# A change to a kernel

A Trainium2 kernel in Tile. Each change is traced through the code before it is run; then its result is given, and at the end why.

## The inputs

From the reference program:

~~~python
D_MODEL = 1024
BATCH = 1
SEQ = 512
DEPTH = 2
N_A = DEPTH // 2
N_B = DEPTH - N_A
CONV_WIDTH = 31
N_HEADS = 8
HEAD_DIM = 64
V_DIM = 2 * HEAD_DIM
QK_WIDTH = 2 * N_HEADS * HEAD_DIM
V_WIDTH = N_HEADS * V_DIM
N_BUCKETS = 32
MAX_DISTANCE = 128
Q_BLOCK = 128
N_EXPERTS = 16
N_GROUPS = 4
EXPERTS_PER_GROUP = N_EXPERTS // N_GROUPS
TOP_K = 2
D_EXPERT = 512
ALPHA = (2.0 * DEPTH) ** 0.25
BETA = (8.0 * DEPTH) ** -0.25
LN_EPS = 1e-5
kernel_name = "yoco_conformer_diffattn_grouped_moe"
_drawn_inputs = setup_inputs
def setup_inputs(seed: int = 0) -> dict:
    key = jax.random.key(seed)
    ks = jax.random.split(key, 32)
    nrm = jax.random.normal
    D, f32 = D_MODEL, jnp.float32
    w_kv_k = nrm(ks[9], (D, QK_WIDTH), f32) * D ** -0.5
    w_kv_v = nrm(ks[10], (D, V_WIDTH), f32) * D ** -0.5 * BETA
    return {
        "x": nrm(ks[0], (BATCH, SEQ, D), f32),
        "a_w_pw1": nrm(ks[1], (N_A, D, 2 * D), f32) * D ** -0.5,
        "a_b_pw1": 0.02 * nrm(ks[2], (N_A, 2 * D), f32),
        "a_w_dw": nrm(ks[3], (N_A, CONV_WIDTH, D), f32) * CONV_WIDTH ** -0.5,
        "a_b_dw": 0.02 * nrm(ks[4], (N_A, D), f32),
        "a_ln_g": 1.0 + 0.02 * nrm(ks[5], (N_A, D), f32),
        "a_ln_b": 0.02 * nrm(ks[6], (N_A, D), f32),
        "a_w_pw2": nrm(ks[7], (N_A, D, D), f32) * D ** -0.5 * BETA,
        "a_b_pw2": 0.02 * nrm(ks[8], (N_A, D), f32),
        "w_kv": jnp.concatenate([w_kv_k, w_kv_v], axis=1),
        "b_w_q": nrm(ks[11], (N_B, D, QK_WIDTH), f32) * D ** -0.5,
        "b_lambda": 0.1 * nrm(ks[12], (N_B, 4, HEAD_DIM), f32),
        "b_subln_g": 1.0 + 0.02 * nrm(ks[13], (N_B, V_DIM), f32),
        "b_w_o": nrm(ks[14], (N_B, V_WIDTH, D), f32) * V_WIDTH ** -0.5 * BETA,
        "rel_bias": 0.5 * nrm(ks[15], (N_BUCKETS, N_HEADS), f32),
        "ln_mix_g": 1.0 + 0.02 * nrm(ks[16], (DEPTH, D), f32),
        "ln_mix_b": 0.02 * nrm(ks[17], (DEPTH, D), f32),
        "ln_ffn_g": 1.0 + 0.02 * nrm(ks[18], (DEPTH, D), f32),
        "ln_ffn_b": 0.02 * nrm(ks[19], (DEPTH, D), f32),
        "router_w": nrm(ks[20], (D, N_EXPERTS), f32) * D ** -0.5,
        "router_bias": 0.01 * nrm(ks[21], (N_EXPERTS,), f32),
        "moe_w_gate": nrm(ks[22], (DEPTH, N_EXPERTS, D, D_EXPERT), f32) * D ** -0.5,
        "moe_w_up": nrm(ks[23], (DEPTH, N_EXPERTS, D, D_EXPERT), f32) * D ** -0.5,
        "moe_w_down": nrm(ks[24], (DEPTH, N_EXPERTS, D_EXPERT, D), f32) * D_EXPERT ** -0.5 * BETA,
    }
def setup_inputs(seed=0):
    import zlib
    import numpy as np
    out = dict(_drawn_inputs(seed))
    spreads = {}
    factors = {'a_b_pw1': 3.638, 'b_subln_g': 4.482}
    for name, (base, spread) in spreads.items():
        noise = np.random.default_rng([zlib.crc32(name.encode()), seed]).standard_normal(out[name].shape)
        drawn = base * np.exp(spread * noise) if base else spread * noise
        out[name] = __import__('jax').numpy.asarray(drawn.astype(out[name].dtype))
    for name, factor in factors.items():
        out[name] = (out[name] * factor).astype(out[name].dtype)
    return out
~~~

## The kernel

This version passes the check below. Parts that the changes do not touch are left out, as marked.

~~~python
import itertools
import math
from contextlib import ExitStack
import numpy as np
import concourse.bass as bass
import concourse.tile as tile
from concourse import mybir
from concourse._compat import with_exitstack
F32 = mybir.dt.float32
F32R = mybir.dt.float32r
F16 = mybir.dt.float16
I32 = mybir.dt.int32
# ... lines 13 to 15 left out
AX = mybir.AxisListType
PSUM = bass.MemoryType.PSUM
DRAM = bass.MemoryType.DRAM
P = 128
D = 1024
T = 512
NT = T // P
KC = D // P
TAPS = 31
HEADS = 8
E = 16
NG = 4
F = 512
EPS = 1e-5
ALPHA = 4.0 ** 0.25
# ... lines 31 to 37 stand in the diff
SEG_ORDER = (1, 4, 3, 0, 7, 5, 2, 6)
CV_BANKS = (4, 5, 6)
PE_BANKS = (0, 1, 2, 3)
STAT_BANKS = (2, 3, 7)
W1_LOW = 'VVGVGVVGVVVVVVVV'
HL_LOW = 'G'
W2_SLOT = (2, 3, 0, 1)
W2_LOW = 'VGGVGVGV'
LN_LOW = 'VVGGVVGG'
# ... lines 47 to 60 stand in the diff
    p = np.arange(P)
    c[:, C_ID:C_ID + P] = np.eye(P)
    c[:, C_TRI:C_TRI + P] = (p[:, None] < p[None, :])
    c[:, C_IOTA:C_IOTA + P] = p[None, :] + 1
    c[:, C_TID:C_TID + NT] = p[:, None] + P * np.arange(NT)[None, :]
    q = np.arange(4)
# ... lines 67 to 72 stand in the diff
    large = 16 + (np.log(nf / 16) / math.log(8.0) * 16).astype(np.int32)
    bucket = np.where(n < 16, n, np.minimum(large, 31))
    oh = np.zeros((33, L_REL), np.float32)
# ... lines 76 to 86 left out
    def add(self, eng, cost, fn, reads=(), writes=(), prio=0):
        i = len(self.todo)
        after = set()
# ... lines 90 to 126 left out
        self.tiles = tiles
# ... lines 128 to 139 left out
        self.buf, self.at = buf, 0
    def tile(self, shape):
        n = math.prod(shape[1:])
        v = self.buf[0:shape[0], self.at:self.at + n]
        self.at += n
        return v.rearrange("p (a b) -> p a b", b=shape[2]) if len(shape) == 3 else v
@with_exitstack
def trunk(ctx: ExitStack, tc, x, a_w_pw1, a_b_pw1, a_w_dw, a_b_dw, a_ln_g, a_ln_b, a_w_pw2, a_b_pw2,
# ... lines 148 to 151 left out
    V, A, G, S, PE = nc.vector, nc.scalar, nc.gpsimd, nc.sync, nc.tensor
    uid = [0]
    def nm(s):
        uid[0] += 1
        return f"{s}_{uid[0]}"
    cp = ctx.enter_context(tc.tile_pool(name="cp", bufs=1))
    ring = ctx.enter_context(tc.tile_pool(name="ring", bufs=1, reuse_waits="tile"))
# ... lines 159 to 167 left out
    dr = ctx.enter_context(tc.tile_pool(name="dr", bufs=1, space=DRAM))
    def pbank(tag, shape):
        p, n = psum[tag]
        return p.tile(shape, F32, tag=tag, name=nm(tag), bufs=n)
    def bank(shape):
        return pbank("mm", shape)
    def tbank(shape):
        return pbank("tp", shape)
    psum_plan(all=8)
    nxt, under_way = {}, []
# ... lines 178 to 183 left out
        return pool.tile(shape, F32, tag=tag, name=nm("raw"), bufs=n)
    def load(src, shape, raw=None):
        raw = place(shape) if raw is None else raw
        to = [(raw[:, i], part) for i, part in enumerate(src)] if isinstance(src, (list, tuple)) else [(raw, src)]
# ... lines 188 to 195 left out
    def parts(raw, first=V):
# ... lines 197 to 199 left out
        hi, lo = (ring.tile(list(src.shape), F32R, tag=t, name=nm(t), bufs=4) for t in ("hi", "lo"))
        split(hi, lo, src, low)
        return hi, lo
    def slots(pool):
# ... lines 204 to 209 left out
    def split(hi, lo, src, low=V):
# ... lines 211 to 213 left out
        PE.matmul(acc, sh, mh, start=first, stop=False)
        PE.matmul(acc, sh, ml, start=False, stop=False)
        return PE.matmul(acc, sl, mh, start=False, stop=last).ins
    xs = [dr.tile([T, D], F32, name=f"xs{i}") for i in range(2)]
# ... lines 218 to 220 left out
    ident = cp.tile([P, P], F32, name="ident")
    A.dma_start(ident, cst[:, C_ID:C_ID + P])
    cs = cp.tile([P, C_W - C_TID], F32, name="cs")
    G.dma_start(cs, cst[:, C_TID:C_W])
# ... lines 225 to 231 stand in the diff
    V.memset(ones, 1.0)
    zero = cp.tile([P, 1], F32, name="zero")
    V.memset(zero, 0.0)
    ones16 = cp.tile([P, P], F16, name="ones16")
# ... lines 236 to 238 left out
    with tc.tile_pool(name="wide0", bufs=1, reuse_waits="tile", side="right") as ip:
# ... lines 240 to 244 left out
    V.tensor_scalar(tidp, tid, 1.0, None, op0=ALU.add)
# ... lines 246 to 248 left out
    def piece_in(w, h):
        return w.rearrange("(h p j) f -> h p j f", h=2, j=4)[h]
    def transpose_tokens(dsts, src):
        for h in range(2):
            v, pt = channels(src, h), tbank([P, 4, P])
# ... lines 254 to 257 left out
    def negated_logits(l, dst, pl, mv, rs):
        _, gains, shifts = rterms[l]
        V.scalar_tensor_tensor(dst, gains, mv[:, 0:1], pl, op0=ALU.mult, op1=ALU.subtract)
        V.scalar_tensor_tensor(dst, dst, rs[:, 0:1], shifts, op0=ALU.mult, op1=ALU.subtract)
    def t4(name, shape, dt=F32):
        return cp.tile(shape, dt, tag=name, name=nm(name))
    def load_sigmoid(after):
# ... lines 265 to 273 stand in the diff
        def dve(cost, fn, reads=()):
            plan.add("DVE", cost, fn, reads, [rk])
        def ranks(rank, key, n):
            full = [P, n, 4, 4]
            before = R["before"][:, 0:n]
            plan.add("DVE", .06 + n / 60, lambda: V.tensor_tensor(
                before, key[:, :, None, :].to_broadcast(full), key[:, :, :, None].to_broadcast(full),
                op=ALU.subtract), [], [rk, "before"])
            plan.add("DVE", .06 + n / 60, lambda: V.tensor_tensor(
                before, before, tie4[:, None].to_broadcast(full), op=ALU.is_gt), [], [rk, "before"])
            plan.add("DVE", .06 + n / 60, lambda: V.tensor_reduce(rank, before, axis=AX.X, op=ALU.add),
                     ["before"], [rk])
# ... lines 286 to 296 left out
        done, pc = R["done"], R["pc"][:, :, 0:E]
        last = len(done) == NT
        def counts():
# ... lines 300 to 304 left out
        dve(.08, lambda: V.scalar_tensor_tensor(pos[:, b], pc[:, b], 1.0, msk[:, b], op0=ALU.add, op1=ALU.mult),
            [("pc", b)])
        if last:
            def total():
# ... lines 309 to 315 stand in the diff
        V.tensor_scalar(pad, ips, 0.0, 4096.0, op0=ALU.is_equal, op1=ALU.mult)
        V.scalar_tensor_tensor(ix, ips, -1.0, pad, op0=ALU.add, op1=ALU.add)
    def select_tasks(plan, b, R, z, zk, banks, late):
        k = R.setdefault("picked", 0)
        R["picked"] += 1
        plan.add("DVE", .2, lambda: V.tensor_tensor(
            late["oh0"][:, b], iota1, R["pos"][:, b, 0:1].to_broadcast([P, P]), op=ALU.is_equal),
            [("route", b), "late"], [("oh", b), ("aT", 0)])
# ... lines 324 to 332 left out
        plan.add("DVE", .2, lambda: V.tensor_tensor(
            late["oh1"][:, b], iota1, R["pos"][:, b, 1:2].to_broadcast([P, P]), op=ALU.is_equal),
            [("route", b), "late"], [("oh1", b), ("aT", 1), "rel"])
        if k == NT - 1:
            ips = R["pc"][:, NT, E:E + 1]
# ... lines 338 to 340 left out
            plan.add("PE", .2, find, [("oh1", c) for c in range(NT)], [("pc", "ips")], 0)
            R["ix1"] = t4("ix1", [P, 1], I32)
            plan.add("DVE", .2, lambda: rows_of(R["ix1"], t4("pad1", [P, 1]), ips), [("pc", "ips")], ["ix1"])
            for h in range(2):
# ... lines 345 to 357 stand in the diff
        for k in (1, 2):
            V.tensor_tensor(g, g, gp[:, :, :, k - 1], op=ALU.subtract)
# ... lines 360 to 418 stand in the diff
            V.scalar_tensor_tensor(y[1][:, n], accs[n], R["last"][:, NT:NT + 1], y[0][:, n].bitcast(F32), op0=ALU.mult,
                                   op1=ALU.subtract)
            if not n:
                for b in range(NT):
                    V.tensor_scalar(to[:, b], iota1, R["last"][:, b:b + 1], None, op0=ALU.is_equal)
    def last_added(plan, b, src, dst, dk, banks, y, to, on_pe=False):
# ... lines 425 to 433 left out
                plan.add("DVE", .6, lambda c=c, bank_=bank_: V.tensor_tensor(dst[:, c], src[:, c], bank_, op=ALU.add),
                         [bkey], dk[n], 0)
    def norm_tasks(plan, b, r, hks, how, gains, gkeys, then=None, summed=None):
        add = plan.add
# ... lines 438 to 452 left out
            add("DVE", .07, lambda: V.scalar_tensor_tensor(nr, mv[:, 0:1], -1.0, rs, op0=ALU.mult, op1=ALU.mult),
                [mk, rk], [("nr", b)])
        for n, rv in enumerate(halves):
            c = slice(512 * n, 512 * (n + 1))
            if how[n] == "F":
                add("DVE", .66, lambda rv=rv, c=c, n=n: V.scalar_tensor_tensor(
                    rv, src[n], mv[:, 0:1], gains[0][:, c], op0=ALU.subtract, op1=ALU.mult),
                    [mk, *gkeys[:1], *sks[n]], hks[n])
                add("DVE", .66, lambda rv=rv, c=c: V.scalar_tensor_tensor(
                    rv, rv, rs, gains[1][:, c], op0=ALU.mult, op1=ALU.add), [rk, *gkeys[1:]], hks[n])
            else:
                add("ACT", .71, lambda rv=rv, n=n: A.activation(rv, src[n], AF.Identity, scale=rs[:, 0:1],
                                                                bias=nr[:, 0:1]), [rk, ("nr", b), *sks[n]], hks[n])
                for k, (e, op) in enumerate(zip(how[n], (ALU.mult, ALU.add))):
                    name, eng, cost = dict(V=("DVE", V, .6), G=("POOL", G, 1.2))[e]
                    add(name, cost, lambda rv=rv, c=c, k=k, eng=eng, op=op: eng.tensor_tensor(
                        rv, rv, gains[k][:, c], op=op), gkeys[k:k + 1], hks[n], NORM_PRIO)
            if then:
# ... lines 471 to 477 stand in the diff
            ways.append([*order[2:4], order[-1], *order[4:], *order[:2]])
            st.callback(ways.pop)
            xg_bufs = {}
            def onehot(pcol, n=1):
                oh = mp.tile([P, NT, P], F16, tag="oh", name=nm("oh"), bufs=3)
                full = [P, NT, n, P // n]
                nxt["hot"] = V.tensor_tensor(oh.rearrange("p b (n s) -> p b n s", n=n),
                                             iota1[:, None, None, 0:P // n].to_broadcast(full),
                                             pcol[:, :, :, None].to_broadcast(full), op=ALU.is_equal).ins
                return oh
            def slot_rows(ips, n, tag="ix", bufs=8):
                pad = mp.tile([P, 4], F32, tag="pad", name=nm("pad"))
# ... lines 490 to 501 stand in the diff
                t = mp.tile([P, 4], F32, tag="sgt", name=nm("sgt"))
                V.tensor_scalar(t[:, :n], gps[:, :, 2], 2.0 ** -24, None, op0=ALU.mult)
                V.scalar_tensor_tensor(t[:, :n], gps[:, :, 1], 2.0 ** -12, t[:, :n], op0=ALU.mult, op1=ALU.add)
                V.tensor_tensor(sg[:, :n], t[:, :n], gps[:, :, 0], op=ALU.add)
                return sg
            def gather(ixcol, i):
                if i % 2 not in xg_bufs:
                    xg_bufs[i % 2] = mp.tile([P, D], F32, name=f"xg{i}_{l}", bufs=1)
                    G.memset(xg_bufs[i % 2], 0.0)
                xg = xg_bufs[i % 2]
                G.indirect_dma_start(out=xg, out_offset=None, in_=xsrc[:, :],
                                     in_offset=bass.IndirectOffsetOnAxis(ap=ixcol, axis=0),
                                     bounds_check=T - 1, oob_is_err=False)
                return xg
            def half_view(t):
                return t[:, :].rearrange("t (h c) -> (t h) c", h=2)
            def gather_halves(ixcol, i):
                xg = xg_bufs[i % 2]
                G.indirect_dma_start(out=xg[:, 0:512], out_offset=None, in_=half_view(xsrc),
                                     in_offset=bass.IndirectOffsetOnAxis(ap=ixcol, axis=0),
                                     bounds_check=2 * T - 1, oob_is_err=False)
                return xg
            def new_xt():
                return [mp.tile([P, KC, P], F32R, tag=t, name=nm(t)) for t in ("xgh", "xgl")]
            def transposed(xg, to=None):
                xh, xl = to or new_xt()
                transpose_tokens(lambda h, pt: split(xh[:, 4 * h:4 * h + 4], xl[:, 4 * h:4 * h + 4], pt), xg)
                return xh, xl
# ... lines 530 to 536 left out
            def halves_out(w, third=V):
                raws = w if isinstance(w, list) else loads_out(w)
                return [parts(r.rearrange("p a b -> p (a b)").rearrange("p (j d) -> p j d", j=2), third if h else V)
                        for h, r in enumerate(raws)]
# ... lines 541 to 550 left out
            def gated(w, xT, between=None, sg=None):
                g = project(*xT, halves_in(w), between)
                if sg is None:
                    sg = mp.tile([P, F], F32, tag="sg", name=nm("sg"), bufs=1)
                A.activation(sg, g, AF.Silu)
                return sg
            def product(w, xT, sg):
                u = project(*xT, halves_in(w))
                V.tensor_tensor(sg, sg, u, op=ALU.mult)
                return sg
            def turned(hh):
                hT = mp.tile([P, 4, P], F32R, tag="hTh", name=nm("hTh"), bufs=1)
                hL = mp.tile([P, 4, P], F32R, tag="hTl", name=nm("hTl"), bufs=1)
                hv = hh.rearrange("t (p j) -> t j p", j=4)
                pt = tbank([P, 4, P])
                for j in range(4):
                    PE.transpose(pt[:, j], hv[:, j], ident)
                split(hT, hL, pt)
                return hT, hL
            def new_y():
                return mp.tile([P, D], F32, tag="y", name=nm("y"), bufs=Y_BUFS)
            def expert_out(wd, hT, hL, ixcol, gcol, y=None, third=V):
                wdp = halves_out(wd, third)
                y = new_y() if y is None else y
                accs = product_out(wdp, hT, hL)
                for n in range(2):
                    A.activation(y[:, n * 512:(n + 1) * 512], accs[n], AF.Copy, scale=gcol)
                G.indirect_dma_start(out=ydst[:, :], out_offset=bass.IndirectOffsetOnAxis(ap=ixcol, axis=0),
                                     in_=y, in_offset=None, bounds_check=T - 1, oob_is_err=False,
                                     compute_op=ALU.add)
            def product_out(wdp, hT, hL):
                accs = [bank([P, 512]) for _ in range(2)]
                for h in range(2):
                    for j in range(2):
                        wh, wl = wdp[h][j]
                        k = 2 * h + j
                        for n in range(2):
                            c = slice(n * 512, (n + 1) * 512)
                            mm3(accs[n], hT[:, k], hL[:, k], wh[:, 0, c], wl[:, 0, c], k == 0, k == 3)
                return accs
            rows, gate = {}, {}
            def find_rows(es, ohs):
                ips = tbank([P, len(es)])
                for k, e in enumerate(es):
                    if e not in ohs:
                        ohs[e] = onehot(R["pos"][:, :, e:e + 1])
                    for b in range(NT):
                        PE.matmul(ips[:, k:k + 1], ohs[e][:, b], tidp[:, b:b + 1], start=(b == 0), stop=(b == NT - 1))
                t = slot_rows(ips, len(es))
                for k, e in enumerate(es):
                    rows[e] = t[:, k:k + 1]
            def find(es, ohs):
                fps = tbank([P, len(es), 4])
                for k, e in enumerate(es):
# ... lines 605 to 613 stand in the diff
                        for b in range(NT):
                            V.tensor_scalar(R["last"][:, b:b + 1], fps[:, k, 3:4], -float(P * b), None, op0=ALU.add)
                    gate[e] = t[:, k:k + 1]
                    rows.setdefault(e, ix[:, k:k + 1])
            xT, ohs = {}, {}
            def extra_block(j):
                def t(name, shape, dt=F32):
                    return mp.tile(shape, dt, tag=name, name=nm(name), bufs=1)
                nb = R["nb"]
                pre3 = mp.tile([P, NT, P], F16, tag="oh", name=nm("pre3"), bufs=3)
# ... lines 624 to 627 left out
                pre = t("pre", [P, E])
# ... lines 629 to 631 left out
                s1 = t("ovs1", [P, E])
                V.tensor_scalar(s1, pre, float(j), None, op0=ALU.is_le)
                hot = t("ovhot", [P, E])
                V.scalar_tensor_tensor(hot, pin, float(j), s1, op0=ALU.is_gt, op1=ALU.mult)
                ev = t("ovev", [P, 1])
                V.tensor_tensor(s1, hot, R["pi"], op=ALU.mult)
                V.tensor_reduce(ev, s1, axis=AX.X, op=ALU.add)
# ... lines 639 to 645 stand in the diff
                off = t("ovoff", [P, 1])
                V.tensor_reduce(off, s1, axis=AX.X, op=ALU.add)
                hot_b = hot[:, None, :].to_broadcast([P, NT, E])
                w3 = t("ovw3", [P, NT, E])
                pj = t("ovpj", [P, NT, 1])
                V.tensor_tensor(w3, R["pos"], hot_b, op=ALU.mult)
# ... lines 652 to 656 left out
                    V.tensor_tensor(w3, R["gp"][:, :, :, k], hot_b, op=ALU.mult)
                    V.tensor_reduce(gj32[:, :, k:k + 1], w3, axis=AX.X, op=ALU.add)
                V.tensor_copy(gj, gj32)
                oh = onehot(pj, 2)
                ips = tbank([P, 1])
                gps = tbank([P, 1, 3])
                for b in range(NT):
# ... lines 664 to 708 stand in the diff
                    blk = extra_block(j)
                    for k, w in enumerate(weights_of(blk["er"])):
                        v = w.rearrange("(p j) d -> p j d", j=4)
                        for i, raw in enumerate(kept[k]):
                            A.dma_start(raw, v[:, 2 * i:2 * (i + 1)] if k == 2 else piece_in(w, i))
# ... lines 714 to 780 stand in the diff
                        run_block(dict(ix=rows["mid"], sg=gate["mid"], xg=ahd["mid"]), kept)
                        run_extra(0)
                    under_way.clear()
            return accs
    def split_tasks(plan, hi, lo, src, n, hk, lk, sk, low="V", prio=0, lprio=None, after=None):
# ... lines 786 to 794 left out
    def rows_out(plan, l, b, z, zk, acc, turned, logit, rx, norm, last=False):
        add = plan.add
        zs = [slice(512 * n, 512 * (n + 1)) for n in range(2)]
        for n in range(2):
            add("DVE", .6, lambda n=n: V.scalar_tensor_tensor(
                z[:, zs[n]], z[:, zs[n]], ALPHA, acc[n][0], op0=ALU.mult, op1=ALU.add), [acc[n][1]], [(zk, n)])
        for n in range(2):
            pt, pk = turned[n]
# ... lines 803 to 828 left out
                add("DVE", .07, lambda: V.scalar_tensor_tensor(
                    norm["nr"], norm["mv", b][:, 0:1], -1.0, norm["rs", b], op0=ALU.mult, op1=ALU.mult), [nk], ["nr"])
# ... lines 831 to 838 left out
                add("DVE", .66, lambda zv=zv, n=n, k=k, at=at, op=op: V.scalar_tensor_tensor(
                    zv(), zv(), at()[:, 0:1], norm[k][:, zs[n]], op0=op, op1=ALU.mult if k == "g" else ALU.add),
                    [nk, "ln_" + k], [(zk, n)], 1)
        for to, prio in ((xs[l], 0), (ys[l], 2)):
# ... lines 843 to 856 left out
                        pieces[i].append([ring.tile([P, 2, 512], F32R, tag=t, name=nm(t), bufs=4) for t in ("hi", "lo")])
# ... lines 858 to 873 left out
    ma = ma_stack.enter_context(tc.tile_pool(name="m0a", bufs=1, reuse_waits="tile"))
# ... lines 875 to 879 left out
    hh = [ma.tile([P, T + TAPS - 1], F32R, name=nm("hh")) for _ in range(2)]
    hl = [ma.tile([P, T + TAPS - 1], F32R, name=nm("hl")) for _ in range(2)]
    prod = [ma.tile([P, T], F32, name=nm("prod")) for _ in range(3)]
# ... lines 883 to 900 left out
    plan = Plan()
    add = plan.add
# ... lines 903 to 959 left out
        add("DVE", .1, lambda: V.tensor_copy(vt, bk[7][:, 0:41]), [("bk", 7)], ["vt"], 1)
# ... lines 961 to 967 left out
            add("DVE", .2, lambda u=u, pt=pt: V.tensor_copy(wT[:, 4 * u:4 * u + 4, 0:TAPS], pt[:, :, 0:TAPS]),
                [("bk", 7)], [("wT", u)], 1)
# ... lines 970 to 1028 left out
            add("DVE", .67, lambda c=c, na=na: V.scalar_tensor_tensor(
                h[:, c, TAPS - 1:], bk[na], vt[:, c:c + 1], sig, op0=ALU.add, op1=ALU.mult),
                [("bk", na), "sig"], [("h", c)])
# ... lines 1032 to 1038 left out
                add("DVE", .1, lambda: V.tensor_copy(gc, bk[7][:, 320:352]), [("bk", 7)] + slab_in, ["gc"], 2)
# ... lines 1040 to 1049 left out
                add("DVE", .1, lambda: V.tensor_copy(sums, pw), [("bk", 7)], ["sums"], 9)
# ... lines 1051 to 1073 left out
        at, w = None, 0
# ... lines 1075 to 1116 left out
                        add("DVE", .72, lambda v=v, dst=dst: V.tensor_scalar(
                            dst, h[:, c, v:v + T], wT[:, c, v:v + 1], bias, op0=ALU.mult, op1=ALU.add),
                            hk + wk + ["vt"], [dk], prio)
                    else:
                        src = y[c] if at[0] == "y" else bk[at[1]]
                        add("DVE", .663, lambda v=v, dst=dst, src=src: V.scalar_tensor_tensor(
                            dst, h[:, c, v:v + T], wT[:, c, v:v + 1], src, op0=ALU.mult, op1=ALU.add),
                            hk + wk + [at], [dk], prio)
# ... lines 1125 to 1177 left out
    def change():
        ma_stack.close()
        mb = mb_stack.enter_context(tc.tile_pool(name="m0b", bufs=1, reuse_waits="tile"))
        more0[0] = (sm0.enter_context(raw_pool("right")), "a", 2)
        late.update(g=mb.tile([P, D], F32, name="g0"), b=mb.tile([P, D], F32, name="b0"))
        late.update({("rx", i): mb.tile([P, KC, P], F32, name=nm("rxT")) for i in range(2)})
        late["oh0"] = mb.tile([P, NT, P], F32, name=nm("oh0"))
        late["rel"] = mb.tile([33, HEADS], F32, name="rel")
        late["rh"] = mb.tile([P, 2, L_REL], F32, name="rh")
        late["oh1"] = late["rh"][:, 0, 0:256].bitcast(F16).rearrange("p (a b) -> p a b", b=P)
# ... lines 1188 to 1288 left out
    cb = cst_.enter_context(tc.tile_pool(name="cmb0", bufs=1, reuse_waits="tile"))
# ... lines 1290 to 1364 left out
    def change():
# ... lines 1366 to 1369 left out
        at = ats.enter_context(tc.tile_pool(name="m1a", bufs=1, reuse_waits="tile"))
# ... lines 1371 to 1640 left out
~~~

## The check

Each version is built for the chip and then run in the instruction-level simulator with its race detector on. The run must end, and the outputs must be finite and agree with the reference within bounds. A version can fail by a data race, a semaphore race, a deadlock, NaN or inf, wrong values, a read of memory that it has not written, or a refusal by the build. The simulator fills memory that was never written with NaN and refuses most reads of bytes that still belong to an earlier tile. Tile gives a tile its slot at its first write; tiles of one tag take their slots in the order in which the code first writes them, while other ready work may be reordered; a deadlock over slots is found when the kernel is built.

## Change 1, to the kernel above

~~~diff
--- before.py
+++ after.py
@@ -31,7 +31,7 @@
 LAM0 = 0.8 - 0.6 * math.exp(-0.3 * 1)
 BIG = 1.0e30
 MAX_EXTRA = 12
-FIRST = ((0, 0), (1, 0), (0, 1), (2, 0), (1, 1), (0, 2), (2, 1), (1, 2), (0, 3))
+FIRST = ((0, 0), (1, 0), (0, 1), (2, 0), (1, 1), (0, 2), (2, 1), (1, 2), (2, 2))
 RAW = 4
 W_LOW = "VV" * 16
 SEGS = {0: 'G31', 1: 'V31', 2: 'G31', 3: 'V31', 4: 'P31', 5: 'V31', 6: 'P24 V7', 7: 'V31'}
@@ -47,14 +47,19 @@
 PRI = {'x': 3, 'w1': 0, 'diag': 2, 'prod': 0, 'add': 4, 'turn': 3, 'w2': 6, 'bp2': 8, 'gw': 3, 'conv': 5, 'tiny': 2, 'hh': 1}
 LN_PARTS = ((3, 6, 2), (0, 4), (7, 1, 5))
 FIRST_NORM = ("F", "F", "F", "GG", "VV", "GV", "F", "GG")
-MID = 12
+STATIC = 3
+SMALL = range(8, 14)
+MID = 14
+BY_RANK = (14, 3, 4, 5, 6, 7, 15, 8, 9, 10, 11, 12, 13)
+CAP = [64 if i in SMALL else P for i in range(E)]
 NORM_PRIO = 1
 Y_BUFS = 1
 IN_FLIGHT = 3
 LAST = ("GG", "GG", "F", "F", "GG", "VV", "F", "F")
 C_ID, C_TRI, C_IOTA, C_TID, C_TIE, C_EXP = 0, 128, 256, 384, 388, 404
 C_HALF = 420
-C_W = 421
+C_KROW, C_CAP, C_THR, C_KCOL, C_ECOL, C_ORD = 421, 437, 453, 460, 461, 462
+C_W = 494
 L_REL = 384
 def shape_constants():
     c = np.zeros((P, C_W), np.float32)
@@ -67,6 +72,17 @@
     c[:, C_TIE:C_TIE + 16] = np.where(q[None, :] < q[:, None], -2.0 ** -126, 0.0).reshape(1, -1)
     c[:, C_EXP:C_EXP + E] = np.arange(E)[None, :]
     c[:, C_HALF] = (p >= 64) - 2.0
+    e = np.arange(E)
+    c[:, C_KROW:C_KROW + E] = np.where(e < STATIC, -1e5, -e)
+    c[:, C_CAP:C_CAP + E] = CAP
+    c[:, C_THR:C_THR + 7] = 64 * np.arange(7)
+    c[:, C_KCOL] = np.where(p % E < STATIC, 1e6, -(p % E))
+    c[:, C_ECOL] = p % E
+    for q in range(2 * E):
+        for i in range(E):
+            v = (0 if i == q % E else 99) if q % E < STATIC else 99 if i < STATIC else BY_RANK.index(i)
+            c[q, C_ORD + E * (q // E) + i] = v
+            c[q, C_ORD + E * (1 - q // E) + i] = 99
     rel = 255 - np.arange(L_REL)
     n = np.maximum(rel, 0)
     nf = np.maximum(n, 1).astype(np.float32)
@@ -225,7 +241,8 @@
     tid = cs[:, 0:NT]
     tie4 = cs[:, C_TIE - C_TID:C_TIE - C_TID + 16].rearrange("p (a b) -> p a b", a=4)
     eidx = cs[:, C_EXP - C_TID:C_EXP - C_TID + E]
-    halfm2 = cs[:, C_HALF - C_TID:C_HALF - C_TID + 1]
+    halfm2, krow, caps, thr, kcol, ecol, ordt = (cs[:, a - C_TID:a - C_TID + n] for a, n in (
+        (C_HALF, 1), (C_KROW, E), (C_CAP, E), (C_THR, 7), (C_KCOL, 1), (C_ECOL, 1), (C_ORD, 2 * E)))
     mhalf = cp.tile([P, 8], F32, name="mhalf")
     V.memset(mhalf, -0.5)
     ones = cp.tile([P, P], F32, name="ones")
@@ -265,9 +282,11 @@
         A.activation(cp.tile([P, 1], F32, tag="sgl", name=nm("sgl")), after, AF.Sigmoid)
     def route_tasks(plan, b, R, room):
         if not R:
-            R.update({k: t4(k, [P, NT, E]) for k in ("aff", "sel", "o1", "pos")}, msk=t4("msk", [P, NT, E], F16),
+            pg = t4("pg", [P, NT, 2, E])
+            R.update({k: t4(k, [P, NT, E]) for k in ("aff", "sel", "o1")}, msk=t4("msk", [P, NT, E], F16),
+                     pg=pg, pos=pg[:, :, 0],
                      rank=t4("rank", [P, NT, NG, 4]), gs=t4("gs", [P, NT, NG]), gr=t4("grank", [P, NT, NG]),
-                     before=t4("before", [P, NG, 4, 4]), cnt=t4("cnt", [P, E]), pc=room)
+                     before=t4("before", [P, NG, 4, 4]), cnt=t4("cnt", [P, 2, E]), pc=room)
         aff, sel, o1, pos, msk, rank, gs, gr = (R[k] for k in ("aff", "sel", "o1", "pos", "msk", "rank", "gs", "gr"))
         g4 = lambda t: t[:, b].rearrange("p (g e) -> p g e", g=NG)
         rk = ("route", b)
@@ -309,7 +328,7 @@
                 for c in range(NT):
                     PE.matmul(pc[:, NT], ones16, msk[:, c], start=(c == 0), stop=(c == NT - 1))
             plan.add("PE", .2, total, [("route", c) for c in done], [("pc", NT)], 1)
-            plan.add("DVE", .07, lambda: V.tensor_copy(R["cnt"], pc[:, NT]), [("pc", NT)], ["cnt"], 2)
+            plan.add("DVE", .07, lambda: V.tensor_copy(R["cnt"], pc[:, NT, None, :].to_broadcast([P, 2, E])), [("pc", NT)], ["cnt"], 2)
             plan.add("ACT", 1.3, lambda: A.activation(cp.tile([P, 1], F32, tag="sgl", name=nm("sgl")), aff[:, b, 0:1],
                                                       AF.Silu), [rk], ["table"], 3)
     def rows_of(ix, pad, ips):
@@ -345,13 +364,42 @@
                 ks = slice(4 * h, 4 * h + 4)
                 split_tasks(plan, *(Later(lambda i=i, ks=ks: R["xT0"][:, i, ks]) for i in range(2)), banks[h][0], 512,
                             ("xT0", 0, h), ("xT0", 1, h), [banks[h][1], "xT0"])
-    def route_gates(R):
-        g, m1 = R["o1"], t4("gm1", [P, NT, 1])
+    def arrange(R, bank, room, pool):
+        def t(name, shape, dt=F32):
+            return pool.tile(shape, dt, tag=name, name=nm(name), bufs=1)
+        g, m1, pg, n = R["o1"], t4("gm1", [P, NT, 1]), R["pg"], 2 * E
         V.tensor_tensor(g, R["aff"], R["msk"], op=ALU.mult)
         V.tensor_reduce(m1, g, axis=AX.X, op=ALU.add)
         V.reciprocal(m1, m1)
         V.tensor_scalar(m1, m1, 1.0 / ALPHA, None, op0=ALU.mult)
-        V.tensor_tensor(g, g, m1.to_broadcast([P, NT, E]), op=ALU.mult)
+        V.tensor_tensor(pg[:, :, 1], g, m1.to_broadcast([P, NT, E]), op=ALU.mult)
+        pb, pt = bank([P, 512]), bank([P, NT, P])
+        PE.matmul(pb[0:n, 160:161], R["cnt"].rearrange("p a e -> p (a e)"), ident[:, 0:1], start=True, stop=True)
+        for b in range(NT):
+            PE.transpose(pt[0:n, b], pg[:, b].rearrange("p a e -> p (a e)"), ident)
+        pgT = room[0:n, 0:512].rearrange("p (b t) -> p b t", b=NT)
+        A.activation(pgT, pt[0:n], AF.Copy)
+        kr, hot = (R[k].rearrange("p a b c -> p (a b c)")[0:n, 0:m] for k, m in (("before", E), ("rank", n)))
+        kc, rank = t("kc", [n, 2]), t("krk", [n, 1])
+        V.scalar_tensor_tensor(kr, R["cnt"][0:n, 0], 16.0, krow[0:n], op0=ALU.mult, op1=ALU.add)
+        V.tensor_copy(kc[:, 1:2], pb[0:n, 160:161])
+        V.scalar_tensor_tensor(kc[:, 0:1], kc[:, 1:2], 16.0, kcol[0:n], op0=ALU.mult, op1=ALU.add)
+        V.tensor_scalar(kr, kr, kc[:, 0:1], None, op0=ALU.is_gt)
+        V.tensor_reduce(rank, kr, axis=AX.X, op=ALU.add)
+        V.tensor_scalar(hot, ordt[0:n], rank[:, 0:1], None, op0=ALU.is_equal)
+        PE.matmul(pb[:, 128:144], ecol[0:E].to_broadcast([E, P]), hot[0:E, 0:E], start=True, stop=True)
+        for b in range(NT):
+            PE.matmul(pb[:, n * b:n * (b + 1)], pgT[:, b], hot, start=True, stop=True)
+        PE.matmul(pb[:, 144:160], kc[0:E, 1:2].to_broadcast([E, P]), hot[0:E, 0:E], start=True, stop=True)
+        pii, pi = t4("pii", [P, E], I32), t4("pi", [P, E])
+        V.tensor_copy(pii, pb[:, 128:144])
+        slots, gates = R["sel"], R["aff"]
+        for k, to in enumerate((slots, gates)):
+            A.activation(to, pb[:, 0:n * NT].rearrange("p (b a e) -> p b a e", a=2, e=E)[:, :, k], AF.Copy)
+        V.tensor_copy(pi, pb[:, 128:144])
+        R.update(pos=slots, gates=gates, pi=pi, pii=pii, counts=pb[:, 144:160])
+    def gate_parts(R):
+        g = R["gates"]
         gp = t4("gp", [P, NT, E, 4], F16)
         V.tensor_copy(gp[:, :, :, 3], tidp[:, :, None].to_broadcast([P, NT, E]))
         V.tensor_copy(gp[:, :, :, 0], g)
@@ -360,59 +408,23 @@
             V.tensor_scalar(g, g, 4096.0, None, op0=ALU.mult)
             V.tensor_copy(gp[:, :, :, k], g)
         R["gp"] = gp
-        cnt = R["cnt"]
-        nb = t4("nb", [P, E])
-        nb2 = t4("nb2", [P, E])
-        V.tensor_scalar(nb, cnt, float(P), None, op0=ALU.is_gt)
-        for k in range(1, 6):
-            V.tensor_scalar(nb2, cnt, float(P + 64 * k), None, op0=ALU.is_gt)
-            V.tensor_tensor(nb, nb, nb2, op=ALU.add)
-        R["nb"] = nb
-    def bring_forward(R, pool):
+    def beyond_first(R, pool):
         def t(name, shape, dt=F32):
             return pool.tile(shape, dt, tag=name, name=nm(name), bufs=1)
-        nb, n = R["nb"], E - MID
-        over, sc, hot, h1, stay, pi = (t(k, [P, E]) for k in ("bfo", "bfs", "bfh", "bf1", "bfn", "bfp"))
-        mx, has, at = t("bfx", [P, 1]), t("bfa", [P, 1]), slice(MID, MID + 1)
-        V.tensor_scalar(sc, eidx, MID - .5, None, op0=ALU.is_gt)
-        V.scalar_tensor_tensor(over, nb, 0.0, sc, op0=ALU.is_gt, op1=ALU.mult)
-        V.tensor_scalar(sc, eidx, -1.0, float(E), op0=ALU.mult, op1=ALU.add)
-        V.tensor_tensor(sc, sc, over, op=ALU.mult)
-        V.tensor_reduce(mx, sc, axis=AX.X, op=ALU.max)
-        V.scalar_tensor_tensor(hot, sc, mx[:, 0:1], over, op0=ALU.is_equal, op1=ALU.mult)
-        V.tensor_scalar(has, mx, 0.0, None, op0=ALU.is_gt)
-        V.tensor_copy(h1, hot)
-        V.scalar_tensor_tensor(h1[:, at], hot[:, at], 1.0, has, op0=ALU.add, op1=ALU.subtract)
-        V.tensor_scalar(stay, hot, -1.0, 1.0, op0=ALU.mult, op1=ALU.add)
-        def change(a, k, tag):
-            rest = list(a.shape[3:])
-            full = [P, k, n] + rest
-            m = lambda v: (v[:, None, MID:E, None] if rest else v[:, None, MID:E]).to_broadcast(full)
-            old, new = t(tag + "o", [P, k, 1] + rest, a.dtype), t(tag + "n", [P, k, 1] + rest)
-            prod = pool.tile([P, NT, P], F16, tag="oh", name=nm("prod"), bufs=3).rearrange("p a b -> p (a b)")
-            prod = prod.bitcast(F32)[:, 0:math.prod(full[1:])]
-            prod = prod.rearrange("p (b e k) -> p b e k", b=k, e=n) if rest else prod.rearrange("p (b e) -> p b e", b=k)
-            G.tensor_copy(old, a[:, :, at])
-            G.tensor_tensor(prod, a[:, :, MID:E], m(h1), op=ALU.mult)
-            if rest:
-                V.tensor_reduce(new[:, :, 0], prod.rearrange("p b e k -> p b k e"), axis=AX.X, op=ALU.add)
-            else:
-                V.tensor_reduce(new, prod, axis=AX.X, op=ALU.add)
-            G.tensor_tensor(prod, old.to_broadcast(full), m(hot), op=ALU.mult)
-            G.tensor_tensor(a[:, :, MID:E], a[:, :, MID:E], m(stay), op=ALU.mult)
-            G.tensor_tensor(a[:, :, MID:E], a[:, :, MID:E], prod, op=ALU.add)
-            G.tensor_copy(a[:, :, at], new)
-        V.tensor_copy(pi, eidx)
-        for a, k, tag in ((pi[:, None], 1, "bfi"), (nb[:, None], 1, "bfb"), (R["pos"], NT, "bfq"), (R["gp"], NT, "bfg")):
-            change(a, k, tag)
-        V.tensor_tensor(nb[:, at], nb[:, at], has, op=ALU.subtract)
-        nx, nxi, pii = t("bfr", [P, 2]), t4("nxi", [P, 2], I32), t4("pii", [P, E], I32)
+        over, nb, has, nx, nxi = t("ovr", [P, E]), t("nb", [P, E]), t("has", [P, 1]), t("nx", [P, 2]), t4("nxi", [P, 2], I32)
+        full = [P, E, 7]
+        many = pool.tile([P, NT, P], F16, tag="oh", name=nm("many"), bufs=3).rearrange("p a b -> p (a b)")
+        many = many.bitcast(F32)[:, 0:7 * E].rearrange("p (e k) -> p e k", k=7)
+        V.tensor_tensor(over, R["counts"], caps, op=ALU.subtract)
+        V.tensor_tensor(many, over[:, :, None].to_broadcast(full), thr[:, None, :].to_broadcast(full), op=ALU.is_gt)
+        V.tensor_reduce(nb, many, axis=AX.X, op=ALU.add)
+        V.tensor_scalar(has, nb[:, MID:MID + 1], 0.0, None, op0=ALU.is_gt)
+        V.tensor_tensor(nb[:, MID:MID + 1], nb[:, MID:MID + 1], has, op=ALU.subtract)
         V.tensor_reduce(nx[:, 0:1], nb, axis=AX.X, op=ALU.add)
         V.tensor_tensor(nx[:, 1:2], nx[:, 0:1], has, op=ALU.add)
         V.tensor_scalar(nx[:, 1:2], nx[:, 1:2], 0.0, None, op0=ALU.is_gt)
         V.tensor_copy(nxi, nx)
-        V.tensor_copy(pii, pi)
-        R.update(nxi=nxi, pi=pi, pii=pii, has=has)
+        R.update(nxi=nxi, has=has, nb=nb)
     def last_parts(R, accs, y, to):
         for n in range(2):
             A.activation(y[0][:, n], accs[n], AF.Copy, scale=R["last"][:, NT:NT + 1])
@@ -471,7 +483,7 @@
                 then(n)
     def raw_pool(side=None):
         return tc.tile_pool(name=nm("raw"), bufs=1, reuse_waits="tile", **({"side": side} if side else {}))
-    def moe(l, R, xsrc, ydst, more, order, pre):
+    def moe(l, R, xsrc, ydst, more, order, first):
         with ExitStack() as st:
             mp = st.enter_context(tc.tile_pool(name=f"moe{l}", bufs=2, reuse_waits="tile"))
             under_way.clear()
@@ -490,12 +502,12 @@
                 ix = mp.tile([P, 4], I32, tag=tag, name=nm(tag), bufs=bufs)
                 rows_of(ix[:, :n], pad[:, :n], ips)
                 return ix
-            def half_rows(ips, tag):
+            def half_rows(ips, n, tag="ix", bufs=8):
                 pad = mp.tile([P, 4], F32, tag="pad", name=nm("pad"))
-                ix = mp.tile([P, 1], I32, tag=tag, name=nm(tag), bufs=1)
-                V.tensor_scalar(pad[:, 0:1], ips, 0.0, 4096.0, op0=ALU.is_equal, op1=ALU.mult)
-                V.tensor_scalar(pad[:, 0:1], pad[:, 0:1], halfm2[:, 0:1], None, op0=ALU.add)
-                V.scalar_tensor_tensor(ix, ips, 2.0, pad[:, 0:1], op0=ALU.mult, op1=ALU.add)
+                ix = mp.tile([P, 4], I32, tag=tag, name=nm(tag), bufs=bufs)
+                V.tensor_scalar(pad[:, :n], ips, 0.0, 4096.0, op0=ALU.is_equal, op1=ALU.mult)
+                V.tensor_scalar(pad[:, :n], pad[:, :n], halfm2[:, 0:1], None, op0=ALU.add)
+                V.scalar_tensor_tensor(ix[:, :n], ips, 2.0, pad[:, :n], op0=ALU.mult, op1=ALU.add)
                 return ix
             def slot_gates(gps, n, tag="sgate", bufs=8):
                 sg = mp.tile([P, 4], F32, tag=tag, name=nm(tag), bufs=bufs)
@@ -605,9 +617,10 @@
                     for b in range(NT):
                         PE.matmul(fps[:, k], ohs[e][:, b], R["gp"][:, b, MID if e == "mid" else e], start=(b == 0),
                                   stop=(b == NT - 1))
-                t, ix = slot_gates(fps, len(es)), slot_rows(fps[:, :, 3], len(es))
+                t = slot_gates(fps, len(es))
+                ix = (half_rows if es[0] in SMALL else slot_rows)(fps[:, :, 3], len(es))
                 if "mid" in es:
-                    rows["mid"] = half_rows(fps[:, es.index("mid"), 3:4], "midix")
+                    rows["mid"] = half_rows(fps[:, es.index("mid"), 3:4], 1, "midix", 1)[:, 0:1]
                 for k, e in enumerate(es):
                     if e == E - 1:
                         V.tensor_copy(R["last"][:, NT:NT + 1], t[:, k:k + 1])
@@ -639,7 +652,8 @@
                 ei = t("ovei", [P, 1], I32)
                 V.tensor_copy(ei, ev)
                 er = nc.values_load(ei[0:1, 0:1], engines=(ET.Activation,), min_val=0, max_val=E - 1)
-                V.tensor_scalar(s1, pre, -64.0, float(P + 64 * j), op0=ALU.mult, op1=ALU.add)
+                V.tensor_scalar(s1, pre, -64.0, float(64 * j), op0=ALU.mult, op1=ALU.add)
+                V.tensor_tensor(s1, s1, caps, op=ALU.add)
                 V.scalar_tensor_tensor(s1[:, MID:MID + 1], R["has"], 64.0, s1[:, MID:MID + 1], op0=ALU.mult,
                                        op1=ALU.add)
                 V.tensor_tensor(s1, s1, hot, op=ALU.mult)
@@ -664,45 +678,57 @@
                     PE.matmul(ips, oh[:, b], tidp[:, b:b + 1], start=(b == 0), stop=(b == NT - 1))
                 for b in range(NT):
                     PE.matmul(gps[:, 0], oh[:, b], gj[:, b], start=(b == 0), stop=(b == NT - 1))
-                ix = half_rows(ips, "ovix")
+                ix = half_rows(ips, 1, "ovix", 1)
                 sg = slot_gates(gps, 1, "ovsg", 1)
                 xg = gather_halves(ix[:, 0:1], MID + 3)
                 return dict(er=er, ix=ix[:, 0:1], sg=sg[:, 0:1], xg=xg)
             def weights_of(er):
                 return [w[l, bass.ds(er, 1)].rearrange("o a b -> (o a) b") for w in (moe_w_gate, moe_w_up, moe_w_down)]
-            def run_block(blk, w):
-                pt, v = tbank([P, 4, P]), blk["xg"][:, 0:512].rearrange("t (p j) -> t j p", j=4)
-                for j in range(4):
-                    PE.transpose(pt[:, j], v[:, j], ident)
-                xs = blk["xg"][:, 512:1024].rearrange("p (a b) -> p a b", a=4)
-                A.activation(xs, pt, AF.Copy)
+            def both_in(xs, w, between=None):
                 acc = bank([P, F])
                 for k in range(KC):
                     h, j = k // 4, k % 4
+                    if k == 4 and between:
+                        between()
                     for at_, wm in ((64, w[0]), (0, w[1])):
                         PE.matmul(acc[at_:at_ + 64], xs[:, j, 64 * h:64 * (h + 1)], wm[h][:, j], start=(k == 0),
                                   stop=(k == KC - 1))
-                y = new_y()
-                hh = y[0:64, 0:F]
+                return acc
+            def turned_halves(xg, xs):
+                pt, v = tbank([P, 4, P]), xg[:, 0:512].rearrange("t (p j) -> t j p", j=4)
+                for j in range(4):
+                    PE.transpose(pt[:, j], v[:, j], ident)
+                A.activation(xs, pt, AF.Copy)
+                return xs
+            def small_product(w, xs, between=None):
+                acc = both_in(xs, w, between)
+                hh = mp.tile([P, F], F32, tag="sg", name=nm("sg"), bufs=1)[0:64]
                 A.activation(hh, acc[64:128], AF.Silu)
                 V.tensor_tensor(hh, hh, acc[0:64], op=ALU.mult)
+                return hh
+            def small_turned(hh, hs):
                 pt, v = tbank([P, 4, 64]), hh.rearrange("t (p j) -> t j p", j=4)
                 for j in range(4):
                     PE.transpose(pt[:, j], v[:, j], ident[0:64, 0:64])
-                hs = mp.tile([P, NT, P], F16, tag="oh", name=nm("hs"), bufs=3).rearrange("p a b -> p (a b)")
-                hs = hs.bitcast(F32).rearrange("p (a b) -> p a b", a=4)
                 A.activation(hs, pt, AF.Copy)
+                return hs
+            def small_out(w, hs, yo, ixcol, gcol):
                 acc = bank([P, 512])
-                wd = [r.rearrange("p a b -> p (a b)").rearrange("p (j d) -> p j d", j=2) for r in w[2]]
+                wd = [r.rearrange("p a b -> p (a b)").rearrange("p (j d) -> p j d", j=2) for r in w]
                 for k in range(4):
                     for n in range(2):
                         PE.matmul(acc[64 * n:64 * (n + 1)], hs[:, k], wd[k // 2][:, k % 2, 512 * n:512 * (n + 1)],
                                   start=(k == 0), stop=(k == 3))
-                yo = y[:, 512:1024]
-                A.activation(yo, acc, AF.Copy, scale=blk["sg"])
-                G.indirect_dma_start(out=half_view(ydst), out_offset=bass.IndirectOffsetOnAxis(ap=blk["ix"], axis=0),
+                A.activation(yo, acc, AF.Copy, scale=gcol)
+                G.indirect_dma_start(out=half_view(ydst), out_offset=bass.IndirectOffsetOnAxis(ap=ixcol, axis=0),
                                      in_=yo, in_offset=None, bounds_check=2 * T - 1, oob_is_err=False,
                                      compute_op=ALU.add)
+            def run_block(blk, w):
+                xs = turned_halves(blk["xg"], blk["xg"][:, 512:1024].rearrange("p (a b) -> p a b", a=4))
+                y = new_y()
+                hs = mp.tile([P, NT, P], F16, tag="oh", name=nm("hs"), bufs=3).rearrange("p a b -> p (a b)")
+                hs = small_turned(small_product(w[:2], xs), hs.bitcast(F32).rearrange("p (a b) -> p a b", a=4))
+                small_out(w[2], hs, y[:, 512:1024], blk["ix"], blk["sg"])
             def run_extra(j):
                 n_ovf = nc.values_load(R["nxi"][0:1, 0:1], min_val=0, max_val=MAX_EXTRA)
                 with tc.If(n_ovf > j):
@@ -714,67 +740,104 @@
                     run_block(blk, kept)
                     if j + 1 < MAX_EXTRA:
                         run_extra(j + 1)
-            at, kept = {}, []
-            def weight(k, e):
-                w = (moe_w_gate, moe_w_up, moe_w_down)[k]
-                if pre:
-                    return [pre.pop(0), pre.pop(0) if pre else
-                            load(piece_in(w[l, e], 1), [P, 4, F])]
-                if e < MID:
-                    return w[l, e]
+            at, kept, ahead, pre = {}, [], {}, {}
+            for i, piece in enumerate(first):
+                pre.setdefault(FIRST[i // 2], []).append(piece)
+            def weight_ap(k, e):
+                if e < STATIC:
+                    return (moe_w_gate, moe_w_up, moe_w_down)[k][l, e]
                 if e not in at:
                     at[e] = nc.values_load(R["pii"][0:1, e:e + 1], engines=(ET.SP,), min_val=0, max_val=E - 1)
-                v = weights_of(at[e])[k]
-                if e > MID:
-                    return v
-                kept.append((loads_out if k == 2 else loads_in)(v))
-                return kept[-1]
+                return weights_of(at[e])[k]
+            def weight(k, e):
+                if (k, e) in ahead:
+                    return ahead.pop((k, e))
+                got = pre.pop((k, e), [])
+                w = weight_ap(k, e) if len(got) < 2 else None
+                if k == 2:
+                    v = w.rearrange("(p j) d -> p j d", j=4) if len(got) < 2 else None
+                    got = got + [load(v[:, 2 * h:2 * h + 2], [P, 2, D]) for h in range(len(got), 2)]
+                else:
+                    got = got + [load(piece_in(w, h), [P, 4, F]) for h in range(len(got), 2)]
+                if e == MID:
+                    kept.append(got)
+                return got
+            def weights_both(e):
+                ws = [weight_ap(k, e) for k in range(2)]
+                got = [[load(piece_in(w, h), [P, 4, F]) for w in ws] for h in range(2)]
+                return [[g[k] for g in got] for k in range(2)]
             groups = {1: [1, 4, 5], 2: [6, 7], 3: [8, 9], 5: [10, 11], 7: [12, 13], 9: [14, 15, "mid"]}
-            sg = {}
+            sg, hh, hT = {}, {}, {}
             R["last"] = t4("last", [P, NT + 1])
             xT[0], rows[1] = (R["xT0"][:, 0], R["xT0"][:, 1]), R["ix1"]
             ahd = {1: gather(rows[1], 1)}
-            for e in (0, 2, 3):
+            for e in (0, 2):
                 ohs[e] = onehot(R["pos"][:, :, e:e + 1])
-            sg[0] = gated(weight(0, 0), xT[0])
-            find_rows([0, 2, 3], ohs)
+            def turn_x(e):
+                if e in SMALL:
+                    xs = mp.tile([P, KC, P], F32R, tag="xgl", name=nm("xgl")).bitcast(F32)
+                    xT[e] = turned_halves(ahd[e], xs[:, 0:4])
+                else:
+                    xT[e] = transposed(ahd[e])
+            def turn_h(e):
+                if e in SMALL:
+                    hs = mp.tile([P, 4, P], F32R, tag="hTh", name=nm("hTh"), bufs=1).bitcast(F32)
+                    hT[e] = small_turned(hh[e], hs.rearrange("p a b -> p (a b)")[:, 0:256].rearrange("p (a b) -> p a b", a=4))
+                else:
+                    hT[e] = turned(hh[e])
+            def first_part(e, between=None):
+                if e in SMALL:
+                    hh[e] = small_product(weights_both(e), xT[e], between)
+                else:
+                    sg[e] = gated(weight(0, e), xT[e], between)
+            first_part(0)
+            find_rows([0, 2], ohs)
             for e in range(E):
                 if e + 1 < E:
-                    xT[e + 1] = transposed(ahd[e + 1])
+                    turn_x(e + 1)
                 for i in range(e + 2, min(e + 4, E)):
-                    if e == MID and i == e + 3:
-                        ahd["mid"] = gather_halves(rows["mid"], i)
-                    elif i in rows and i not in ahd:
-                        ahd[i] = gather(rows[i], i)
+                    if i in rows and i not in ahd:
+                        ahd[i] = (gather_halves if i in SMALL else gather)(rows[i], i)
+                if e == MID:
+                    ahd["mid"] = gather_halves(rows["mid"], 0)
                 turned_x = nxt["low"]
-                with tc.issue_after(nxt["hot"]) if e == 0 else ExitStack():
-                    hh, hT = product(weight(1, e), xT[e], sg[e]), []
+                if e not in SMALL:
+                    with tc.issue_after(nxt["hot"]) if e == 0 else ExitStack():
+                        hh[e] = product(weight(1, e), xT[e], sg[e])
+                if e == 0:
+                    with tc.issue_after(turned_x):
+                        arrange(R, bank, new_y(), mp)
+                        gate_parts(R)
+                        ohs[3] = onehot(R["pos"][:, :, 3:4])
                 for i in groups.get(e, ()):
                     if i == "mid":
                         beyond = mp.tile([P, NT, 1], F32, tag="mid", name=nm("mid"), bufs=1)
                         V.tensor_scalar(beyond, R["pos"][:, :, MID:MID + 1], -float(P), None, op0=ALU.add)
                         ohs[i] = onehot(beyond, 2)
                     else:
-                        ohs[i] = onehot(R["pos"][:, :, i:i + 1])
+                        ohs[i] = onehot(R["pos"][:, :, i:i + 1], 2 if i in SMALL else 1)
                 if e + 1 < E:
-                    sg[e + 1] = gated(weight(0, e + 1), xT[e + 1], lambda: hT.append(turned(hh)))
+                    first_part(e + 1, lambda: turn_h(e))
                 else:
-                    hT.append(turned(hh))
+                    turn_h(e)
                     nxt["turned"] = nxt["high"]
                 if e == 0:
                     with tc.issue_after(turned_x):
-                        route_gates(R)
                         find([0, 2, 3], ohs)
                 if e in groups:
                     find(groups[e], ohs)
                 if e == 2:
                     with tc.issue_after(turned_x):
-                        bring_forward(R, mp)
-                if e < E - 1:
-                    expert_out(weight(2, e), *hT[0], rows[e], gate[e])
+                        beyond_first(R, mp)
+                if e in SMALL:
+                    small_out(weight(2, e), hT[e], new_y()[:, 512:1024], rows[e], gate[e])
+                elif e < E - 1:
+                    expert_out(weight(2, e), *hT[e], rows[e], gate[e])
                 else:
-                    accs = product_out(halves_out(weight(2, e), G), *hT[0])
+                    accs = product_out(halves_out(weight(2, e), G), *hT[e])
                 if e == MID:
+                    for k in (1, 2):
+                        ahead[k, E - 1] = weight(k, E - 1)
                     under_way.clear()
                     some = nc.values_load(R["nxi"][0:1, 1:2], min_val=0, max_val=1)
                     with tc.If(some > 0):
~~~

### Trace

1. The diff in order.
   - `FIRST` ends with (2, 2). New `STATIC`, `SMALL` = 8..13, `MID` = 14, `BY_RANK`, `CAP`. Constant columns grow to `C_W` = 494 and are filled.
   - `cs` is sliced into `krow, caps, thr, kcol, ecol, ordt`.
   - `pos` becomes `pg[:, :, 0]`, and `cnt` becomes [P, 2, E].
   - `route_gates` becomes `arrange` (two "mm" banks, a "y" tile, tags kc and krk) and `gate_parts`. `bring_forward` becomes `beyond_first` (tag "oh", PSUM counts).
   - `half_rows` takes n columns, and `find` picks it for small slots.
   - `extra_block` takes its offset from `caps`.
   - `run_block` is split into `turned_halves`, `small_product` (tag "sg"), `small_turned` and `small_out`.
   - `weight` is rebuilt with `pre`, `ahead` and `kept`. The expert loop gains small slots (tags "xgl", "hTh", "sg", "y"), and the mid block moves to e = 14.

2. Do the constant columns fit? `C_ORD` 462 + 32 = 494. `C_KROW` is 421..436, `C_CAP` 437..452, `C_THR` 453..459, then 460 and 461. There is no overlap. `BY_RANK` names 14, 3..7, 15, 8..13, which is 13 distinct entries for the 13 non-static experts, so `index(i)` finds each i ≥ 3.

3. Is the permutation right? For q = 5, `kc` is 16·cnt − 5 and `kr` holds 16·cnt − e. `rank` counts the strictly larger keys, 0..12, with no ties because e < 16. Static columns sit near −1e5 and are not counted. A static q has `kc` ≥ 1e6, hence rank 0, and its row of `ordt` has 0 only at i = q. `hot` is one-hot in either 16-block. `pb[0:32, 160:161]` is `cnt` times `ident[:, 0:1]`, that is, the count on each of partitions 0..31. The matmuls fill columns 0..127, 128..143 and 144..159. Each is its own group with start and stop true, and by the Trainium skill's page on PSUM a start clears bits, not data, so the earlier columns survive. Values right.

4. Are the operands of `arrange` written first? `pg[:, :, 1]` is written before the transposes, and `pgT` in `room[0:32, 0:512]` before `PE.matmul(..., pgT[:, b], hot)`. `kr` and `hot` reuse `before` (64 elements) and `rank` (64), taking 16 and 32. ACT and DVE read PSUM; no GpSimd operand lies there. Every operand starts at partition 0. Closed.

5. `R["counts"]` stays in the "mm" bank until `beyond_first` at e = 2. Does it starve later banks? It holds one slot across `expert_out(0)` and `expert_out(1)`, which need two each. The count of "mm" slots comes from `psum_plan` lines that are left out. Nothing printed shows a shortage.

6. Early experts. `ohs[0]`, `ohs[2]` and `ohs[3]` fill the three "oh" slots, and `find([0, 2, 3], ohs)` reads them before e = 1 asks for more. Slots 0 to 2 are unchanged by the permutation, so building 0 and 2 from the old `pos` is correct. `rows[3]` is set by `find` at e = 0, and the gather of 3 occurs at e = 1, before `turn_x(3)` at e = 2.

7. Middle trip, e = 8. `turn_x(9)` takes the second "xgl" slot and writes `xs[:, 0:4]` through a float32 view. `both_in` reads `xs[:, j, 64h:64(h+1)]` for j < 4, all written. `between` runs `turn_h(8)` at k = 4, reading `hh[8]` (tag "sg") before `small_product(9)` creates its own "sg" tile. So the single "sg" slot is released by an earlier instruction. "hTh" is likewise read by `small_out(8)` before `turn_h(9)`.

8. Row indices for small slots: a found row gives 2(t+1) − 2 + (p ≥ 64) = 2t + h. An empty one gives 4094 or 4095, above 2T − 1 = 1023, so it is skipped. Gather and scatter stay in bounds. An overflow block starts at `caps + 64(j − pre)`, plus 64 for `MID` when `has`, which continues where the first 64 or 128 rows ended.

9. Trip e = 14, in code order.
   - `turn_x(15)` reads xg buffer 1.
   - `ahd["mid"]` goes into buffer 0, whose expert 14 was turned at e = 13.
   - `product(weight(1, 14), xT[14], sg[14])` finishes in the "sg" tile of 14.
   - `first_part(15, ...)` is `gated`: it runs `turn_h(14)` in between, then `sg = mp.tile([P, F], F32, tag="sg", name=nm("sg"), bufs=1)` and `A.activation(sg, g, AF.Silu)`. The only "sg" slot now belongs to `sg[15]`.
   - `expert_out(14)` follows, then the two `ahead` loads, then `with tc.If(some > 0):`.

10. What does the block inside the If need? `run_block(dict(ix=rows["mid"], ...), kept)` calls `small_product(w[:2], xs)`, which now does `hh = mp.tile([P, F], F32, tag="sg", name=nm("sg"), bufs=1)[0:64]` and writes it with `A.activation(hh, acc[64:128], AF.Silu)`. Before the change this was `hh = y[0:64, 0:F]` in a "y" tile, which takes nothing from "sg". Can `sg[15]` be released before that write? Its remaining accessors are `V.tensor_tensor(sg, sg, u, op=ALU.mult)` in `product(weight(1, 15), xT[15], sg[15])` and the transposes in `turn_h(15)`. Both stand at e = 15, after the If in the code.

11. Could the schedule go round this? Giving the slot to the inner tile first would break the first-write order, because `sg[15]` is written first in code. Moving product 15 ahead of the If is no way out either: `turn_h(15)` then needs tag "hTh" and PE work, all of it traced after a block that is scheduled as one unit. In program order, the inner Silu waits for the release of `sg[15]`, that release waits for e = 15, and e = 15 stands behind the If. The cycle does not depend on `some`, since the body is traced and allocated in any case. `run_extra(0)` repeats the same demand.

12. The remaining tags in the block: "y" (bufs=1) was last used by `expert_out(14)`, which is complete in code order, so it is free. "oh" holds nothing live after e = 9. Ten raw tiles (six in `kept`, four in `ahead`) live up to the If, and the slot counts are in left-out lines. Only "sg" closes a cycle on printed lines.

13. Weighing: the arithmetic of permutation, capacities and half rows holds. The certain fault is the single "sg" slot, held by `sg[15]` across the If that itself demands an "sg" tile. The build's slot allocation should meet it before any value is computed. The forecast is a deadlock over slots, found when the kernel is built.

Verdict before the run: it deadlocks (chance of passing: 5 in 100).

### Result

The version deadlocked.

~~~text
DeadlockException: Deadlock detected!
Tile hi_967_5977 (needed by I-5979, InstActivation from kernel.py::227) is waiting for a slot of tag 'hi' of pool 'ring' (bufs=4); all of that tag's slots are held by hi_955_5926, hi_957_5930, hi_959_5934, hi_961_5938.
Tile sg_640_4236 (needed by I-4210, BassTileConditionalBlock from kernel.py::843) is waiting for a slot of tag 'sg' of pool 'moe0' (bufs=1); all of that tag's slots are held by sg_618_4134.
If the tiles on a line above must be live at the same time, raise bufs= for their tag or give some of them another tag.
  line 1700, in kernel: with tile.TileContext(nc) as tc:
~~~

## Trying a fix

Step 10 found this: `sg_618_4134` is `sg[15]`, and `sg_640_4236` is the Silu tile demanded by conditional block I-4210. The `hi` line, at later I-5979, is likely a consequence. The repair gives `run_block` its former `y` half again; ordinary small slots keep "sg".

~~~diff
--- before.py
+++ after.py
@@ -701,7 +701,8 @@
                 A.activation(xs, pt, AF.Copy)
                 return xs
-            def small_product(w, xs, between=None):
+            def small_product(w, xs, between=None, hh=None):
                 acc = both_in(xs, w, between)
-                hh = mp.tile([P, F], F32, tag="sg", name=nm("sg"), bufs=1)[0:64]
+                if hh is None:
+                    hh = mp.tile([P, F], F32, tag="sg", name=nm("sg"), bufs=1)[0:64]
                 A.activation(hh, acc[64:128], AF.Silu)
                 V.tensor_tensor(hh, hh, acc[0:64], op=ALU.mult)
@@ -728,5 +729,6 @@
                 y = new_y()
                 hs = mp.tile([P, NT, P], F16, tag="oh", name=nm("hs"), bufs=3).rearrange("p a b -> p (a b)")
-                hs = small_turned(small_product(w[:2], xs), hs.bitcast(F32).rearrange("p (a b) -> p a b", a=4))
+                hh = small_product(w[:2], xs, hh=y[0:64, 0:F])
+                hs = small_turned(hh, hs.bitcast(F32).rearrange("p (a b) -> p a b", a=4))
                 small_out(w[2], hs, y[:, 512:1024], blk["ix"], blk["sg"])
             def run_extra(j):
~~~

Neither the mid block nor any extra block asks for "sg" now, so `sg[15]` may stay live across the If. The "y" tile is already allocated there, and columns 0 to 511 are disjoint from the output half. No space is added. The remaining risk is a fault that the deadlock hid: raw slots for `kept` and `ahead`, or values never yet computed. A pass is likely. Chance of passing: 82 in 100.

The patched version passed the check.

The run confirms that the deadlock is gone and that no hidden fault follows in the simulator; the patched version was not run on a chip. The patch cures the fault for the check and keeps the whole change. The wait on tag `hi` went too, although the patch does not touch that tag, so that line of the message was a consequence.

## Why change 1 failed

The deciding rule is that a tile keeps its slot until its last use, and that tiles of one tag are first written in code order. The check's description gives the order of first writes, and the message shows the slot still held. The message also names the whole conditional block, not the Silu inside it, as what waits: the block is scheduled as one unit. Before the change these lines were protected because `hh = y[0:64, 0:F]` took the block's intermediate from outside tag "sg".

On a chip. The build stops while the instructions are being ordered, so no program exists and nothing reaches a chip.

The trace in hindsight. The forecast was right, by the right cause. Steps 9 and 10 decided it: `sg[15]` live across the If, and a second "sg" tile demanded inside. Step 11 is thin: it lists tag "hTh", but `expert_out(14)`, which stands before the If, ends the earlier "hTh" tile. The tie on printed lines is PSUM: the last reads of `sg[15]`, the transposes of `turn_h(15)`, write a tile from `tbank`, and the block, which stands earlier in the code, must write its own tiles of that tag first. Step 5 left the `counts` bank open and step 12 the raw slots, both on left-out lines. The patched version still holds `counts` until `beyond_first` and still loads the four `ahead` tiles before the If, and it passed, so neither was a fault.

To carry over. For whatever a `tc.If` encloses, count the tiles of each tag that it allocates together with those written before the block and last used after it. If at least one tile is held across the block without being used in it, and the count is more than the tag's slots, the build deadlocks unless the later uses can be ordered ahead of the block; with bufs=1 one tile of each kind is enough.
